# A change to a kernel

A Trainium2 kernel in Tile. Each change is traced through the code before it is run; then its result is given, and at the end why.

## The inputs

From the reference program:

~~~python
D_MODEL = 2048
BATCH = 1
SEQ = 256
DEPTH = 1
CHUNK = 64
Q_BLOCK = 128
FOX_HEADS = 8
FOX_HEAD_DIM = 128
FOX_WIDTH = FOX_HEADS * FOX_HEAD_DIM
CONV_WIDTH = 1024
CONV_K = 3
N_BRANCHES = 2
PLE_DIM = 256
N_GROUPS = 4
EXPERTS_PER_GROUP = 8
N_EXPERTS = N_GROUPS * EXPERTS_PER_GROUP
TOP_K_IN_GROUP = 2
EXPERT_FF = 512
NORM_EPS = 1e-6
IN_COLS = 3 * FOX_WIDTH + FOX_HEADS + 3 * CONV_WIDTH + N_BRANCHES * D_MODEL
kernel_name = "hybrid_fox_shortconv_hiermoe_block"
_drawn_inputs = setup_inputs
def setup_inputs(seed: int = 0) -> dict:
    key = jax.random.key(seed)
    ks = jax.random.split(key, 20)
    f32 = jnp.float32
    D, L = D_MODEL, DEPTH
    nrm = lambda k, shape, fan_in: jax.random.normal(k, shape, f32) * (fan_in ** -0.5)
    gain = lambda k, shape: 1.0 + 0.01 * jax.random.normal(k, shape, f32)
    return {
        "x": jax.random.normal(ks[0], (BATCH, SEQ, D), f32),
        "p": jax.random.normal(ks[1], (DEPTH, BATCH, SEQ, PLE_DIM), f32),
        "g_mix": gain(ks[2], (L, D)),
        "w_in": nrm(ks[3], (L, D, IN_COLS), D),
        "b_f": jax.random.uniform(ks[4], (L, FOX_HEADS), f32, 1.0, 4.0),
        "conv_w": nrm(ks[5], (L, CONV_K, CONV_WIDTH), CONV_K),
        "w_branch_a": nrm(ks[6], (L, FOX_WIDTH, D), FOX_WIDTH),
        "w_branch_b": nrm(ks[7], (L, CONV_WIDTH, D), CONV_WIDTH),
        "w_out": nrm(ks[8], (L, D, D), D),
        "g_ffn": gain(ks[9], (L, D)),
        "w_router_group": nrm(ks[10], (L, D, N_GROUPS), D),
        "b_router_group": 0.01 * jax.random.normal(ks[11], (L, N_GROUPS), f32),
        "w_router_expert": nrm(ks[12], (L, D, N_EXPERTS), D),
        "b_router_expert": 0.01 * jax.random.normal(ks[13], (L, N_EXPERTS), f32),
        "w_gate_up": nrm(ks[14], (L, N_EXPERTS, D, 2 * EXPERT_FF), D),
        "w_down": nrm(ks[15], (L, N_EXPERTS, EXPERT_FF, D), EXPERT_FF),
        "g_ple": gain(ks[16], (L, D)),
        "w_ple_gate": nrm(ks[17], (L, D, D), D),
        "w_ple_proj": nrm(ks[18], (L, PLE_DIM, D), PLE_DIM),
        "g_final": gain(ks[19], (D,)),
    }
def setup_inputs(seed=0):
    import zlib
    import numpy as np
    out = dict(_drawn_inputs(seed))
    spreads = {}
    factors = {'g_mix': 3.024,
     'g_ffn': 4.388,
     'b_router_group': 6.888,
     'b_router_expert': 8.0,
     'g_ple': 8.0,
     'g_final': 5.838}
    for name, (base, spread) in spreads.items():
        noise = np.random.default_rng([zlib.crc32(name.encode()), seed]).standard_normal(out[name].shape)
        drawn = base * np.exp(spread * noise) if base else spread * noise
        out[name] = __import__('jax').numpy.asarray(drawn.astype(out[name].dtype))
    for name, factor in factors.items():
        out[name] = (out[name] * factor).astype(out[name].dtype)
    return out
~~~

## The kernel

This version passes the check below.

~~~python
from contextlib import ExitStack
import concourse.bass as bass
import concourse.tile as tile
from concourse import mybir
from concourse._compat import with_exitstack
F32 = mybir.dt.float32
FR = mybir.dt.float32r
BF = mybir.dt.bfloat16
I32 = mybir.dt.int32
U32 = mybir.dt.uint32
AF = mybir.ActivationFunctionType
OP = mybir.AluOpType
AX = mybir.AxisListType
P = 128
T = 256
NT = 2
D = 2048
KD = D // P
H = 8
FW = 1024
CW = 1024
NG = 4
EPG = 8
NE = 32
FF = 512
PD = 256
CAP = 32
EPS = 1e-6
BIG = 1024.0
NEG = -1.0e30
LOOK = 3
@with_exitstack
def block_kernel(
    ctx: ExitStack,
    tc: tile.TileContext,
    x, p, g_mix, w_in, b_f, conv_w, w_branch_a, w_branch_b, w_out, g_ffn,
    w_router_group, b_router_group, w_router_expert, b_router_expert,
    w_gate_up, w_down, g_ple, w_ple_gate, w_ple_proj, g_final, out,
):
    nc = tc.nc
    V, S, G, PE, SY = nc.vector, nc.scalar, nc.gpsimd, nc.tensor, nc.sync
    const = ctx.enter_context(tc.tile_pool(name="const", bufs=1))
    small = ctx.enter_context(tc.tile_pool(name="small", bufs=2))
    blocks = ctx.enter_context(tc.tile_pool(name="blocks", bufs=1))
    ev = ctx.enter_context(tc.tile_pool(name="ev", bufs=2))
    dram = ctx.enter_context(tc.tile_pool(name="dram", bufs=1, space=bass.MemoryType.DRAM))
    psum = ctx.enter_context(tc.tile_pool(name="psum", bufs=4, space=bass.MemoryType.PSUM))
    ctx.enter_context(tc.manual_schedule())
    uid = [0]
    def nm(s):
        uid[0] += 1
        return f"{s}_{uid[0]}"
    def acc():
        return psum.tile([P, 512], F32, name=nm("acc"), tag="acc")
    def tmp():
        return psum.tile([P, 512], F32, name=nm("tmp"), tag="tmp")
    def blk(b, shape, dt=F32):
        return blocks.tile(shape, dt, name=nm(f"b{b}"), tag=f"b{b}")
    xs = [blk(21 + t, [P, D]) for t in range(NT)]
    xr = x.rearrange("o (t p) d -> p (o t) d", p=P)
    def load_x(c):
        for t in range(NT):
            SY.dma_start(out=xs[t][:, c * 512:(c + 1) * 512], in_=xr[:, t, c * 512:(c + 1) * 512])
    gp = ev.tile([72, P], F32, name="gp", tag="pt")
    SY.dma_start(out=gp[0:16, :], in_=g_mix.rearrange("o (c p) -> (o c) p", p=P))
    S.dma_start(out=gp[16:32, :], in_=g_ffn.rearrange("o (c p) -> (o c) p", p=P))
    S.dma_start(out=gp[32:48, :], in_=g_ple.rearrange("o (c p) -> (o c) p", p=P))
    S.dma_start(out=gp[48:72, :], in_=conv_w.rearrange("o j (c p) -> (o j c) p", p=P))
    load_x(0)
    jp = ev.tile([P, P], I32, name="jp", tag="lg")
    G.iota(jp, pattern=[[1, P]], base=0, channel_multiplier=-1)
    ident = const.tile([P, P], F32, name="ident")
    V.tensor_scalar(ident, jp, 0.0, None, op0=OP.is_equal)
    bfb = const.tile([P, H], F32, name="bfb")
    rb = const.tile([P, NG + NE], F32, name="rb")
    wr = small.tile([P, KD, NG + NE], F32, name="wr", tag="wr", bufs=1)
    gps = tmp()
    PE.transpose(gps[:, 0:72], gp, ident[0:72, 0:72])
    gc = const.tile([P, 72], F32, name="gc")
    V.tensor_copy(gc, gps[:, 0:72])
    ntri = const.tile([P, T], F32, name="ntri")
    V.tensor_scalar(ntri[:, 0:P], jp, 0.0, -1.0, op0=OP.is_ge, op1=OP.mult)
    V.memset(ntri[:, P:T], -1.0)
    mask = const.tile([P, P], F32, name="mask")
    V.tensor_scalar(mask, jp, 0.0, NEG, op0=OP.is_gt, op1=OP.mult)
    strib = const.tile([P, P], BF, name="strib")
    V.tensor_scalar(strib, jp, 0.0, None, op0=OP.is_gt)
    onesb = const.tile([P, P], BF, name="onesb")
    V.memset(onesb, 1.0)
    iof = const.tile([P, NE], F32, name="iof")
    G.iota(iof, pattern=[[1, NE]], base=0, channel_multiplier=0, allow_small_or_imprecise_dtypes=True)
    iob = const.tile([P, CAP], F32, name="iob")
    V.tensor_scalar(iob, iof[:, 0:CAP], -BIG, None, op0=OP.add)
    LG = const.tile([P, NT, 8], F32, name="LG")
    V.memset(LG, NEG)
    def rms(dst, parts):
        n = parts.shape[-1]
        ms = small.tile([P, NT], F32, name=nm("ms"), tag="ms")
        V.reduce_sum(ms, parts, axis=AX.X)
        V.tensor_scalar(ms, ms, 1.0 / D, EPS, op0=OP.mult, op1=OP.add)
        sq = small.tile([P, NT], F32, name=nm("sq"), tag="sq")
        S.activation(sq, ms, AF.Sqrt)
        V.reciprocal(dst, sq)
        t1 = small.tile([P, NT], F32, name=nm("t1"), tag="t1")
        V.tensor_mul(t1, dst, dst)
        V.tensor_mul(t1, t1, ms)
        V.tensor_scalar(t1, t1, -0.5, 1.5, op0=OP.mult, op1=OP.add)
        V.tensor_mul(dst, dst, t1)
    def split(h, l, src, scale=None):
        if scale is None:
            S.activation(h, src, AF.Copy)
            V.tensor_sub(l, src, h.bitcast(F32))
        else:
            S.activation(h, src, AF.Copy, scale=scale)
            V.scalar_tensor_tensor(l, src, scale, h.bitcast(F32), op0=OP.mult, op1=OP.subtract)
    fillers = []
    def pump(n=1):
        while n > 0 and fillers:
            try:
                next(fillers[0])
                n -= 1
            except StopIteration:
                fillers.pop(0)
    def drain():
        while fillers:
            pump()
    def rotate(lst):
        lst.append(lst.pop(0))
        return lst[-1]
    Y4 = 23
    EARLY = [23, 1, 2, 3, 8, 9, 10, 11, 12, 13, 20]
    free = EARLY + [18, 19, 14, 15, 16, 17, 5, 6, 7, 0]
    def rot_blk(shape):
        return blk(rotate(free), shape)
    def retire(*bs):
        for b in bs:
            free.remove(b)
    class Experts:
        def __init__(self, alloc):
            self.alloc = alloc
            self.q = []
            self.n = 0
        def load_to(self, n):
            while self.n < min(n, 12 * NE):
                e, c = divmod(self.n, 12)
                if c < 8:
                    wt = self.alloc([P, 2, 2 * FF])
                    SY.dma_start(out=wt, in_=w_gate_up[0, e, 2 * c * P:(2 * c + 2) * P, :].rearrange(
                        "(k p) n -> p k n", p=P))
                else:
                    wt = self.alloc([P, D])
                    SY.dma_start(out=wt, in_=w_down[0, e, (c - 8) * P:(c - 7) * P, :])
                self.q.append(wt)
                self.n += 1
        def get(self, n):
            self.load_to(n + 1)
            return self.q.pop(0)
    ex1 = Experts(rot_blk)
    class Gemm:
        def __init__(self, spool, load):
            self.sp = spool
            self.load = load
            self.halves = []
            self.ns = 0
            self.nl = 0
            self.i = 0
            self.cur = {}
            self.look = LOOK
        def add(self, src, col, n, ks, acts, evac, before=None):
            cell = {}
            for k in range(0, ks, 2):
                self.halves.append((src, col, n, ks, k, acts, evac, before, cell))
        def load_to(self, j):
            while self.nl < min(j, len(self.halves)):
                src, col, n, ks, k, acts, evac, before, cell = self.halves[self.nl]
                kt = 4 if n > 256 else 8
                if k % kt == 0:
                    w = self.load([P, kt, n])
                    SY.dma_start(out=w, in_=src[0, k * P:(k + kt) * P, col:col + n].rearrange(
                        "(k p) n -> p k n", p=P))
                    cell[k] = w
                self.nl += 1
        def split_to(self, j):
            self.load_to(j)
            while self.ns < min(j, len(self.halves)):
                src, col, n, ks, k, acts, evac, before, cell = self.halves[self.ns]
                kt = 4 if n > 256 else 8
                w = cell[k - k % kt]
                sb = self.sp([P, 2, 2, n])
                split(sb[:, 0], sb[:, 1], w[:, k % kt:k % kt + 2, :])
                self.cur[self.ns] = sb
                self.ns += 1
        def run(self, upto=None, per=1):
            end = len(self.halves) if upto is None else upto
            while self.i < end:
                i = self.i
                src, col, n, ks, k, acts, evac, before, cell = self.halves[i]
                self.split_to(i + 1)
                if k == 0:
                    if before:
                        before()
                    cell["ps"] = [acc() for _ in range(NT)]
                self.split_to(i + 1 + self.look)
                sb = self.cur.pop(i)
                for kk in range(2):
                    for t in range(NT):
                        ah, al = acts(k + kk, t)
                        o = cell["ps"][t][:, 0:n]
                        PE.matmul(o, ah, sb[:, 0, kk, :], start=(k + kk == 0), stop=False)
                        PE.matmul(o, ah, sb[:, 1, kk, :], start=False, stop=False)
                        PE.matmul(o, al, sb[:, 0, kk, :], start=False, stop=(k + kk == ks - 1))
                if k + 2 == ks:
                    evac(cell["ps"])
                self.i += 1
                if src is w_out and 20 in RING and self.nl >= len(self.halves) - 34:
                    RING.remove(20)
                if src is w_out and self.i % 3 == 0:
                    ex1.load_to(min(ex1.n + 1, len(EARLY)))
                pump(per)
    def pairs(h, l):
        return lambda k, t: (h[:, k, t * P:(t + 1) * P], l[:, k, t * P:(t + 1) * P])
    HT_H, HT_L = (0, 1), (2, 3)
    MG = ((4, 5), (6, 7))
    RING = [18, 19, 20]
    SPLIT = [14, 15, 16, 17]
    def ring(shape):
        return blk(rotate(RING), shape)
    def sblk(shape):
        return blk(rotate(SPLIT), shape, FR)
    r1 = const.tile([P, NT], F32, name="r1")
    rq = const.tile([P, NT], F32, name="rq")
    r2 = const.tile([P, NT], F32, name="r2")
    ss1 = const.tile([P, NT, 4], F32, name="ss1")
    ss2 = const.tile([P, NT, 5], F32, name="ss2")
    rps = None
    if True:
        hTh = [blk(b, [P, 8, T], FR) for b in HT_H]
        hTl = [blk(b, [P, 8, T], FR) for b in HT_L]
        def hact(k, t):
            sl = slice(t * P, (t + 1) * P)
            return hTh[k // 8][:, k % 8, sl], hTl[k // 8][:, k % 8, sl]
        g = Gemm(sblk, ring)
        def make_h(c4):
            for c in range(4 * c4, 4 * c4 + 4, 2):
                pv = tmp().rearrange("p (c t) -> p c t", c=2)
                for cc in range(2):
                    for t in range(NT):
                        PE.transpose(pv[:, cc, t * P:(t + 1) * P], xs[t][:, (c + cc) * P:(c + cc + 1) * P], ident)
                for cc in range(2):
                    split(hTh[c // 8][:, c % 8 + cc, :], hTl[c // 8][:, c % 8 + cc, :], pv[:, cc, :], gc[:, c + cc:c + cc + 1])
        qT = blk(4, [P, H, T])
        kT = blk(5, [P, H, T])
        vs = blk(6, [P, NT, FW])
        fs = small.tile([P, NT, H], F32, name="fs", tag="fs", bufs=1)
        ath = blk(8, [P, H, T], FR)
        atl = blk(9, [P, H, T], FR)
        bmh = blk(10, [P, H, T], FR)
        bml = blk(11, [P, H, T], FR)
        def norm1():
            for t in range(NT):
                for c in range(4):
                    jk = ev.tile([P, 512], F32, name=nm("jk"), tag="lg")
                    S.activation(jk, xs[t][:, c * 512:(c + 1) * 512], AF.Square, accum_out=ss1[:, t, c:c + 1])
                    if c % 2:
                        yield
            rms(r1, ss1)
            V.tensor_scalar(rq, r1, float(P) ** -0.5, None, op0=OP.mult)
            yield
        def late_loads():
            for _ in range(6):
                yield
            SY.dma_start(out=bfb, in_=b_f.broadcast_to([P, H]))
            SY.dma_start(out=rb[:, 0:NG], in_=b_router_group.broadcast_to([P, NG]))
            SY.dma_start(out=rb[:, NG:], in_=b_router_expert.broadcast_to([P, NE]))
            SY.dma_start(out=wr[:, :, 0:NG], in_=w_router_group.rearrange("o (k p) c -> p (o k) c", p=P))
            SY.dma_start(out=wr[:, :, NG:], in_=w_router_expert.rearrange("o (k p) c -> p (o k) c", p=P))
            yield
        fillers.append(norm1())
        fillers.append(late_loads())
        def scaled(dst, ps, r, n=512):
            S.activation(dst[:, 0, :], ps[0][:, 0:n], AF.Copy, scale=r[:, 0:1])
            V.tensor_scalar(dst[:, 1, :], ps[1][:, 0:n], r[:, 1:2], None, op0=OP.mult)
        def qk_evac(dst, j, r):
            def f(ps):
                sbt = blk(12, [P, NT, 512])
                scaled(sbt, ps, r)
                def gen():
                    yield
                    for t in range(NT):
                        pt = tmp().rearrange("p (h t) -> p h t", h=4)
                        for h in range(4):
                            PE.transpose(pt[:, h, :], sbt[:, t, h * P:(h + 1) * P], ident)
                        V.tensor_copy(dst[:, 4 * j:4 * j + 4, t * P:(t + 1) * P], pt)
                        yield
                fillers.append(gen())
            return f
        for j in range(2):
            g.add(w_in, j * 512, 512, KD, hact, qk_evac(qT, j, rq))
        for j in range(2):
            g.add(w_in, FW + j * 512, 512, KD, hact, qk_evac(kT, j, r1))
        def attention():
            z = fs
            ab = small.tile([P, NT, H], F32, name="ab", tag="ab", bufs=1)
            V.tensor_scalar(ab, z, -1.0, None, op0=OP.mult)
            V.tensor_tensor(ab, ab, z, op=OP.max)
            yield
            S.activation(ab, ab, AF.Exp, scale=-1.0)
            yield
            yield
            S.activation(ab, ab, AF.Ln, bias=1.0)
            lf = small.tile([P, NT, H], F32, name="lf", tag="lf", bufs=1)
            V.scalar_tensor_tensor(lf, z, 0.0, ab, op0=OP.min, op1=OP.subtract)
            yield
            yield
            cp = tmp()
            PE.matmul(cp[:, 0:H], ntri[:, 0:P], lf[:, 0, :], start=True, stop=True)
            PE.matmul(cp[:, H:2 * H], ntri[:, P:T], lf[:, 0, :], start=True, stop=False)
            PE.matmul(cp[:, H:2 * H], ntri[:, 0:P], lf[:, 1, :], start=False, stop=True)
            cs = small.tile([P, NT, H], F32, name="cs", tag="cs", bufs=1)
            V.tensor_scalar(cs, cp[:, 0:2 * H].rearrange("p (t h) -> p t h", t=NT), -1.0, None, op0=OP.mult)
            yield
            ncB = blk(7, [P, H, T])
            crow = dram.tile([H, T], F32, name="crow")
            ct = tmp()
            PE.matmul(ct[0:H, 0:T], lf[:, 0, :], ntri, start=True, stop=False)
            PE.matmul(ct[0:H, P:T], lf[:, 1, :], ntri[:, 0:P], start=False, stop=True)
            cts = ev.tile([H, T], F32, name="cts", tag="pt")
            V.tensor_copy(cts, ct[0:H, 0:T])
            G.dma_start(out=crow, in_=cts)
            G.dma_start(out=ncB, in_=crow.rearrange("h t -> (h t)").rearrange("(o n) -> o n", o=1).broadcast_to(
                [P, H * T]).rearrange("p (h t) -> p h t", h=H))
            for _ in range(4):
                yield
            for h4 in range(0, H, 4):
                V.tensor_add(ncB[:, h4:h4 + 4, P:T], ncB[:, h4:h4 + 4, P:T],
                             mask[:, None, :].to_broadcast([P, 4, P]))
                yield
            def logits(h):
                pl = tmp()
                PE.matmul(pl[:, 0:P], qT[:, h, 0:P], kT[:, h, 0:P], start=True, stop=True)
                PE.matmul(pl[:, P:P + T], qT[:, h, P:T], kT[:, h, :], start=True, stop=True)
                lg = ev.tile([P, 384], F32, name=nm("lg"), tag="lg")
                V.scalar_tensor_tensor(lg[:, 0:P], pl[:, 0:P], cs[:, 0, h:h + 1], ncB[:, h, 0:P],
                                       op0=OP.add, op1=OP.add)
                V.tensor_add(lg[:, 0:P], lg[:, 0:P], mask)
                V.scalar_tensor_tensor(lg[:, P:384], pl[:, P:384], cs[:, 1, h:h + 1], ncB[:, h, :],
                                       op0=OP.add, op1=OP.add)
                m = small.tile([P, 4], F32, name=nm("m"), tag="m")
                V.reduce_max(m[:, 0:1], lg[:, 0:P], axis=AX.X, negate=True)
                V.reduce_max(m[:, 1:2], lg[:, P:384], axis=AX.X, negate=True)
                S.activation(lg[:, 0:P], lg[:, 0:P], AF.Exp, bias=m[:, 0:1], accum_out=m[:, 2:3])
                S.activation(lg[:, P:384], lg[:, P:384], AF.Exp, bias=m[:, 1:2], accum_out=m[:, 3:4])
                V.reciprocal(m[:, 2:4], m[:, 2:4])
                V.tensor_scalar(lg[:, 0:P], lg[:, 0:P], m[:, 2:3], None, op0=OP.mult)
                V.tensor_scalar(lg[:, P:384], lg[:, P:384], m[:, 3:4], None, op0=OP.mult)
                return lg
            def ptrans(lg):
                pt = tmp()
                for i in range(3):
                    PE.transpose(pt[:, i * P:(i + 1) * P], lg[:, i * P:(i + 1) * P], ident)
                ptb = ev.tile([P, 384], F32, name=nm("pt"), tag="pt")
                S.activation(ptb, pt[:, 0:384], AF.Copy)
                return ptb
            def pv(h, ptb):
                po = tmp()
                PE.matmul(po[:, 0:T], vs[:, 0, h * P:(h + 1) * P], ptb[:, 0:T], start=True, stop=False)
                PE.matmul(po[:, P:T], vs[:, 1, h * P:(h + 1) * P], ptb[:, T:384], start=False, stop=True)
                split(ath[:, h, :], atl[:, h, :], po[:, 0:T])
            lgs, pts = {}, {}
            for s in range(H + 2):
                if s < H:
                    lgs[s] = logits(s)
                    yield
                if 0 <= s - 1 < H:
                    pts[s - 1] = ptrans(lgs.pop(s - 1))
                    yield
                if s >= 2:
                    pv(s - 2, pts.pop(s - 2))
                    yield
        def v_evac(j):
            def f(ps):
                n = 344 if j < 2 else 336
                for t in range(NT):
                    o = vs[:, t, j * 344:j * 344 + n]
                    if t == 0:
                        S.activation(o, ps[t][:, 0:n], AF.Copy, scale=r1[:, t:t + 1])
                    else:
                        V.tensor_scalar(o, ps[t][:, 0:n], r1[:, t:t + 1], None, op0=OP.mult)
                    if j == 2:
                        V.scalar_tensor_tensor(fs[:, t, :], ps[t][:, n:344], r1[:, t:t + 1], bfb,
                                               op0=OP.mult, op1=OP.add)
                if j == 2:
                    fillers.append(attention())
            return f
        for j in range(3):
            g.add(w_in, 2 * FW + j * 344, 344, KD, hact, v_evac(j))
        U0 = 3 * FW + H
        B0 = U0 + CW
        C0 = B0 + CW
        GA = C0 + CW
        GB = GA + D
        conv = {}
        def u_evac(j):
            def f(ps):
                ub = blk(12, [P, 2, NT, 512])
                scaled(ub[:, 0], ps, r1)
                conv["u"] = ub
            return f
        def cg_evac(j):
            def f(ps):
                us = conv["u"][:, 0]
                for t in range(NT):
                    V.scalar_tensor_tensor(us[:, t, :], ps[t], r1[:, t:t + 1], us[:, t, :],
                                           op0=OP.mult, op1=OP.mult)
                zy = blk(13, [P, 2, 4, T])
                zT, yT = zy[:, 0], zy[:, 1]
                conv["y"] = yT
                def gen():
                    yield
                    for t in range(NT):
                        pt = tmp().rearrange("p (h t) -> p h t", h=4)
                        for h in range(4):
                            PE.transpose(pt[:, h, :], us[:, t, h * P:(h + 1) * P], ident)
                        S.activation(zT[:, :, t * P:(t + 1) * P], pt, AF.Copy)
                        yield
                    for c in range(4):
                        w = [gc[:, 48 + 8 * k + 4 * j + c:49 + 8 * k + 4 * j + c] for k in range(3)]
                        V.tensor_scalar(yT[:, c, :], zT[:, c, :], w[2], None, op0=OP.mult)
                        V.scalar_tensor_tensor(yT[:, c, 1:T], zT[:, c, 0:T - 1], w[1], yT[:, c, 1:T],
                                               op0=OP.mult, op1=OP.add)
                        V.scalar_tensor_tensor(yT[:, c, 2:T], zT[:, c, 0:T - 2], w[0], yT[:, c, 2:T],
                                               op0=OP.mult, op1=OP.add)
                        if c % 2:
                            yield
                fillers.insert(0, gen())
            return f
        def bg_evac(j):
            def f(ps):
                sbt = conv["u"][:, 1]
                scaled(sbt, ps, r1)
                yT = conv["y"]
                def gen():
                    yield
                    for t in range(NT):
                        pt = tmp().rearrange("p (h t) -> p h t", h=4)
                        for h in range(4):
                            PE.transpose(pt[:, h, :], sbt[:, t, h * P:(h + 1) * P], ident)
                        sl = slice(t * P, (t + 1) * P)
                        V.tensor_mul(yT[:, :, sl], pt, yT[:, :, sl])
                        split(bmh[:, 4 * j:4 * j + 4, sl], bml[:, 4 * j:4 * j + 4, sl], yT[:, :, sl])
                        yield
                fillers.insert(0, gen())
            return f
        for j in range(2):
            g.add(w_in, U0 + j * 512, 512, KD, hact, u_evac(j))
            g.add(w_in, C0 + j * 512, 512, KD, hact, cg_evac(j))
            g.add(w_in, B0 + j * 512, 512, KD, hact, bg_evac(j))
        merged = {}
        sig = {}
        def gate_evac(which):
            def f(ps):
                if which == "a":
                    sig["t"] = blk(12, [P, 2, NT, 512])
                sg = sig["t"][:, "ab".index(which)]
                for t in range(NT):
                    S.activation(sg[:, t, :], ps[t], AF.Sigmoid, scale=r1[:, t:t + 1])
                sig[which] = sg
            return f
        def a_evac(ps):
            sg = sig["a"]
            for t in range(NT):
                V.tensor_mul(sg[:, t, :], ps[t], sg[:, t, :])
        def b_evac(n):
            def f(ps):
                sa, sb_ = sig["a"], sig["b"]
                for t in range(NT):
                    V.tensor_mul(sb_[:, t, :], ps[t], sb_[:, t, :])
                    V.tensor_add(sa[:, t, :], sa[:, t, :], sb_[:, t, :])
                def gen():
                    yield
                    for t in range(NT):
                        pt = tmp().rearrange("p (h t) -> p h t", h=4)
                        for h in range(4):
                            PE.transpose(pt[:, h, :], sa[:, t, h * P:(h + 1) * P], ident)
                        mh, ml = merged[n // 2]
                        c0 = 4 * (n % 2)
                        split(mh[:, c0:c0 + 4, t * P:(t + 1) * P], ml[:, c0:c0 + 4, t * P:(t + 1) * P], pt)
                        yield
                fillers.insert(0, gen())
            return f
        def alloc_merged():
            drain()
            for i, bb in enumerate(MG):
                merged[i] = tuple(blk(b, [P, H, T], FR) for b in bb)
        aact = pairs(ath, atl)
        bact = pairs(bmh, bml)
        for n in range(4):
            g.add(w_in, GA + n * 512, 512, KD, hact, gate_evac("a"))
            g.add(w_in, GB + n * 512, 512, KD, hact, gate_evac("b"))
            g.add(w_branch_a, n * 512, 512, H, aact, a_evac, alloc_merged if n == 0 else None)
            g.add(w_branch_b, n * 512, 512, H, bact, b_evac(n))
        def mact(k, t):
            mh, ml = merged[k // 8]
            return mh[:, k % 8, t * P:(t + 1) * P], ml[:, k % 8, t * P:(t + 1) * P]
        x1g = {}
        def o_evac(n, col, w):
            def f(ps):
                if n == 4:
                    dum = small.tile([P, 1], F32, name=nm("dum"), tag="dum", bufs=1)
                    S.activation(dum, ss1[:, 0, 0:1], AF.Sqrt)
                sl = slice(col, col + w)
                for t in range(NT):
                    V.tensor_add(xs[t][:, sl], ps[t][:, 0:w], xs[t][:, sl])
                for t in range(NT):
                    jk = ev.tile([P, 512], F32, name=nm("jk"), tag="lg")
                    S.activation(jk[:, 0:w], xs[t][:, sl], AF.Square, accum_out=ss2[:, t, n:n + 1])
                def gen():
                    nonlocal rps
                    if n == 0:
                        rps = tmp()
                        x1g["t"] = blk(0, [P, 2, 4, T])
                    nch, c0 = w // P, col // P
                    xg_ = x1g["t"][:, n % 2, 0:nch]
                    if n < 3:
                        yield
                    for t in range(NT):
                        pt = tmp().rearrange("p (h t) -> p h t", h=4)[:, 0:nch]
                        for h in range(nch):
                            PE.transpose(pt[:, h, :], xs[t][:, (c0 + h) * P:(c0 + h + 1) * P], ident)
                        V.tensor_mul(xg_[:, :, t * P:(t + 1) * P], pt,
                                     gc[:, 16 + c0:16 + c0 + nch].unsqueeze(2).to_broadcast([P, nch, P]))
                        yield
                    for h in range(nch):
                        k = c0 + h
                        PE.matmul(rps[0:NG + NE, 0:T], wr[:, k, :], xg_[:, h, :], start=(k == 0), stop=(k == KD - 1))
                        if h % 2:
                            yield
                fillers.append(gen())
            return f
        for n in range(4):
            if n < 3:
                g.add(w_out, n * 512, 512, KD, mact, o_evac(n, n * 512, 512))
            else:
                for h in range(2):
                    g.add(w_out, n * 512 + h * 256, 256, KD, mact, o_evac(n + h, n * 512 + h * 256, 256))
        g.look = 0
        for c in range(4):
            g.load_to(2 * c + 1)
            if c < 3:
                load_x(c + 1)
            make_h(c)
            if c:
                g.run(2 * c, 0)
            g.split_to(2 * c + 2)
        g.look = LOOK
        pump(3)
        g.run(7, 0)
        pump(3)
        g.run()
        drain()
        rms(r2, ss2)
        lT = ev.tile([NG + NE, T], F32, name="lT", tag="pt")
        V.tensor_copy(lT, rps[0:NG + NE, 0:T])
        pr = tmp()
        for t in range(NT):
            PE.transpose(pr[:, t * 36:(t + 1) * 36], lT[:, t * P:(t + 1) * P], ident[0:36, 0:36])
        LE = small.tile([P, NT, NE], F32, name="LE", tag="LE", bufs=1)
        for t in range(NT):
            V.scalar_tensor_tensor(LG[:, t, 0:NG], pr[:, t * 36:t * 36 + NG], r2[:, t:t + 1], rb[:, 0:NG],
                                   op0=OP.mult, op1=OP.add)
            V.scalar_tensor_tensor(LE[:, t, :], pr[:, t * 36 + NG:(t + 1) * 36], r2[:, t:t + 1], rb[:, NG:],
                                   op0=OP.mult, op1=OP.add)
    gm8 = small.tile([P, NT, 8], F32, name="gm8", tag="gm8", bufs=1)
    gi8 = small.tile([P, NT, 8], U32, name="gi8", tag="gi8", bufs=1)
    for t in range(NT):
        V.max(gm8[:, t, :], LG[:, t, :])
        V.max_index(gi8[:, t, :], gm8[:, t, :], LG[:, t, :])
    gif = small.tile([P, NT, 1], F32, name="gif", tag="gif", bufs=1)
    V.tensor_copy(gif, gi8[:, :, 0:1])
    pen = small.tile([P, NT, NG], F32, name="pen", tag="pen", bufs=1)
    V.tensor_tensor(pen, iof[:, None, 0:NG].to_broadcast([P, NT, NG]), gif.to_broadcast([P, NT, NG]),
                    op=OP.not_equal)
    for t in range(NT):
        lv = LE[:, t, :].rearrange("p (g e) -> p g e", g=NG)
        V.scalar_tensor_tensor(lv, pen[:, t, :].unsqueeze(2).to_broadcast([P, NG, EPG]), NEG, lv,
                               op0=OP.mult, op1=OP.add)
    v8 = small.tile([P, NT, 8], F32, name="v8", tag="v8", bufs=1)
    i8 = small.tile([P, NT, 8], U32, name="i8", tag="i8", bufs=1)
    for t in range(NT):
        V.max(v8[:, t, :], LE[:, t, :])
        V.max_index(i8[:, t, :], v8[:, t, :], LE[:, t, :])
    i2 = small.tile([P, NT, 2], F32, name="i2", tag="i2", bufs=1)
    V.tensor_copy(i2, i8[:, :, 0:2])
    M1 = small.tile([P, NT, NE], F32, name="M1", tag="M1", bufs=1)
    M2 = small.tile([P, NT, NE], F32, name="M2", tag="M2", bufs=1)
    Mb = small.tile([P, NT, NE], BF, name="Mb", tag="Mb", bufs=1)
    for k, M in ((0, M1), (1, M2)):
        V.tensor_tensor(M, iof[:, None, :].to_broadcast([P, NT, NE]),
                        i2[:, :, k:k + 1].to_broadcast([P, NT, NE]), op=OP.is_equal)
    V.tensor_add(Mb, M1, M2)
    pp_ = tmp()
    PE.matmul(pp_[:, 0:NE], strib, Mb[:, 0, :], start=True, stop=True)
    PE.matmul(pp_[:, NE:2 * NE], onesb, Mb[:, 0, :], start=True, stop=False)
    PE.matmul(pp_[:, NE:2 * NE], strib, Mb[:, 1, :], start=False, stop=True)
    pos = const.tile([P, NT, NE], F32, name="pos")
    V.scalar_tensor_tensor(pos, Mb, -BIG, pp_[:, 0:2 * NE].rearrange("p (t e) -> p t e", t=NT),
                           op0=OP.mult, op1=OP.add)
    nri = const.tile([P, 1], I32, name="nri")
    def counts():
        cn = tmp()
        for t in range(NT):
            PE.matmul(cn[:, 0:NE], onesb, Mb[:, t, :], start=(t == 0), stop=(t == 1))
        mx = small.tile([P, 1], F32, name="mx", tag="mx", bufs=1)
        V.reduce_max(mx, cn[:, 0:NE], axis=AX.X)
        ge = small.tile([P, 8], F32, name="ge", tag="ge", bufs=1)
        V.tensor_scalar(ge, iof[:, 0:8], float(CAP), mx[:, 0:1], op0=OP.mult, op1=OP.is_lt)
        nrf = small.tile([P, 1], F32, name="nrf", tag="nrf", bufs=1)
        V.reduce_sum(nrf, ge, axis=AX.X)
        V.tensor_copy(nri, nrf)
    iob4 = iob[:, None, :].to_broadcast([P, 4, CAP])
    Wt = const.tile([P, NT, NE], F32, name="Wt")
    def weights():
        gm = small.tile([P, NT], F32, name="gm", tag="gm", bufs=1)
        V.tensor_scalar(gm, gm8[:, :, 0], -1.0, None, op0=OP.mult)
        vm = small.tile([P, NT], F32, name="vm", tag="vm", bufs=1)
        V.tensor_scalar(vm, v8[:, :, 0], -1.0, None, op0=OP.mult)
        sm = small.tile([P, NT, 2], F32, name="sm", tag="sm", bufs=1)
        eg = small.tile([P, NT, 8], F32, name="eg", tag="eg", bufs=1)
        ee = small.tile([P, NT, NE], F32, name="ee", tag="ee", bufs=1)
        pk = small.tile([P, NT, 2], F32, name="pk", tag="pk", bufs=1)
        for t in range(NT):
            S.activation(eg[:, t, :], LG[:, t, :], AF.Exp, bias=gm[:, t:t + 1], accum_out=sm[:, t, 0:1])
            S.activation(ee[:, t, :], LE[:, t, :], AF.Exp, bias=vm[:, t:t + 1], accum_out=sm[:, t, 1:2])
            S.activation(pk[:, t, :], v8[:, t, 0:2], AF.Exp, bias=vm[:, t:t + 1])
        V.reciprocal(sm, sm)
        V.tensor_tensor(pk, pk, sm[:, :, 1:2].to_broadcast([P, NT, 2]), op=OP.mult)
        den = small.tile([P, NT, 1], F32, name="den", tag="den", bufs=1)
        V.reduce_sum(den, pk, axis=AX.X)
        V.reciprocal(den, den)
        V.tensor_tensor(pk, pk, sm[:, :, 0:1].to_broadcast([P, NT, 2]), op=OP.mult)
        V.tensor_tensor(pk, pk, den.to_broadcast([P, NT, 2]), op=OP.mult)
        for t in range(NT):
            V.tensor_scalar(Wt[:, t, :], M1[:, t, :], pk[:, t, 0:1], None, op0=OP.mult)
            V.scalar_tensor_tensor(Wt[:, t, :], M2[:, t, :], pk[:, t, 1:2], Wt[:, t, :], op0=OP.mult, op1=OP.add)
    x2 = [None, None]
    def quad_sel(q):
        SS = ev.tile([P, 2, NT, 4, CAP], F32, name=nm("SS"), tag="lg")
        for t in range(NT):
            for e in range(4):
                V.tensor_scalar(SS[:, 1, t, e, :], iob, pos[:, t, 4 * q + e:4 * q + e + 1], r2[:, t:t + 1],
                                op0=OP.is_equal, op1=OP.mult)
        return SS
    def gather(xg, Sr, c4):
        ps = tmp().rearrange("p (c s) -> p c s", c=4)
        for c in range(4):
            k = 4 * c4 + c
            for t in range(NT):
                PE.matmul(ps[:, c, :], xs[t][:, k * P:(k + 1) * P], Sr[:, t].rearrange("p e s -> p (e s)"),
                          start=(t == 0), stop=(t == 1))
        V.tensor_mul(xg[:, 4 * c4:4 * c4 + 4, :], ps,
                     gc[:, 16 + 4 * c4:20 + 4 * c4].unsqueeze(2).to_broadcast([P, 4, P]))
    def quad_wsel(Sq, SwT, q):
        ps = tmp()
        for t in range(NT):
            V.tensor_tensor(Sq[:, t], pos[:, t, 4 * q:4 * q + 4].unsqueeze(2).to_broadcast([P, 4, CAP]), iob4,
                            op=OP.is_equal)
            V.tensor_tensor(Sq[:, t], Sq[:, t], Wt[:, t, 4 * q:4 * q + 4].unsqueeze(2).to_broadcast([P, 4, CAP]),
                            op=OP.mult)
            PE.transpose(ps[:, t * P:(t + 1) * P], Sq[:, t].rearrange("p e s -> p (e s)"), ident)
        V.tensor_copy(SwT, ps[:, 0:T])
        return SwT
    def gate_up(e, i, xg, c, gu, ex):
        wt = ex.get(12 * e + c)
        for kk in range(2):
            k = 2 * c + kk
            wv = wt[:, kk, :].rearrange("p (a b) -> p a b", a=2)
            for j in range(4):
                PE.matmul(gu[32 * j:32 * j + 32, 0:2 * P], xg[:, k, CAP * i:CAP * i + CAP],
                          wv[:, :, P * j:P * j + P], start=(k == 0), stop=(k == KD - 1), tile_position=(0, 32 * j))
    def hidden(gu):
        hh = ev.tile([P, 2, P], F32, name=nm("hh"), tag="pt")
        sg, hT = hh[:, 0], hh[:, 1]
        S.activation(sg, gu[:, 0:P], AF.Sigmoid)
        V.tensor_mul(sg, gu[:, 0:P], sg)
        V.tensor_mul(sg, gu[:, P:2 * P], sg)
        ph = tmp()
        PE.transpose(ph[:, 0:P], sg, ident)
        S.activation(hT, ph[:, 0:P], AF.Copy)
        return hT
    def down(e, i, hT, y4, ex):
        py = [acc(), acc()]
        for f in range(4):
            wt = ex.get(12 * e + 8 + f)
            for c in range(4):
                PE.matmul(py[c % 2][32 * c:32 * c + 32, :], hT[:, 32 * f:32 * f + 32], wt[:, 512 * c:512 * c + 512],
                          start=(f == 0), stop=(f == 3), tile_position=(0, 32 * c))
        for c in range(4):
            o = y4[CAP * i:CAP * i + CAP, 512 * c:512 * c + 512]
            if c % 2 == 0:
                S.activation(o, py[0][32 * c:32 * c + 32, :], AF.Copy)
            else:
                V.tensor_copy(o, py[1][32 * c:32 * c + 32, :])
    def combine(SwT, y4, base, extra=None):
        for c in range(4):
            sl = slice(512 * c, 512 * c + 512)
            for t in range(NT):
                ps = acc()
                PE.matmul(ps, SwT[:, t * P:(t + 1) * P], y4[:, sl], start=True, stop=True)
                V.tensor_add(x2[t][:, sl], ps, base[t][:, sl])
            if extra:
                extra(c)
    ss3 = const.tile([P, NT, 4], F32, name="ss3")
    ss4 = const.tile([P, NT, 5], F32, name="ss4")
    r3 = const.tile([P, NT], F32, name="r3")
    r4 = const.tile([P, NT], F32, name="r4")
    ppl = []
    tail = {}
    def ple_load():
        retire(12, 13)
        psb = blk(13, [P, NT, PD])
        SY.dma_start(out=psb, in_=p.rearrange("l o (t p) c -> p (l o t) c", p=P))
        tail["psb"] = psb
    def ple_proj():
        pTt = small.tile([P, 2, T], F32, name="pTt", tag="wr", bufs=1)
        for t in range(NT):
            pt = tmp()
            for c in range(2):
                PE.transpose(pt[:, c * P:(c + 1) * P], tail["psb"][:, t, c * P:(c + 1) * P], ident)
            V.tensor_copy(pTt[:, :, t * P:(t + 1) * P], pt[:, 0:2 * P].rearrange("p (c t) -> p c t", c=2))
        ws = []
        for c in range(2):
            wt = rot_blk([P, D])
            SY.dma_start(out=wt, in_=w_ple_proj[0, c * P:(c + 1) * P, :])
            ws.append(wt)
        for t in range(NT):
            ppl.append(blk(12 + t, [P, D]))
            for n in range(4):
                ps = acc()
                for c in range(2):
                    PE.matmul(ps, pTt[:, c, t * P:(t + 1) * P], ws[c][:, 512 * n:512 * n + 512],
                              start=(c == 0), stop=(c == 1))
                S.activation(ppl[t][:, 512 * n:512 * n + 512], ps, AF.Copy)
    def y4_tile(ex, initial):
        if initial:
            ex.load_to(12)
            retire(Y4)
        return blk(Y4, [P, D])
    def experts(ex, first, extra=None):
        for q in range(8):
            SS = quad_sel(q)
            Sq, Sr = SS[:, 0], SS[:, 1]
            xg = blk(4, [P, KD, P])
            y4 = None
            SwT = None
            for i in range(4):
                e = 4 * q + i
                if first and e == 1:
                    ex.load_to(len(free) + 1)
                    retire(0, 1)
                if first and e == 27:
                    ple_load()
                if first and e == 30:
                    retire(14, 15, 16, 17, 5, 6, 18, 19, 20)
                gu = acc()
                for c in range(8):
                    if i == 0 and c % 2 == 0:
                        gather(xg, Sr, c // 2)
                    gate_up(e, i, xg, c, gu, ex)
                hT = hidden(gu)
                if first and q == 7 and i == 1:
                    ple_proj()
                if y4 is None:
                    y4 = y4_tile(ex, first and q == 0)
                down(e, i, hT, y4, ex)
                if i == 0:
                    if first and q == 0:
                        counts()
                        weights()
                    SwT = quad_wsel(Sq, SS[:, 1].rearrange("p t e s -> p (t e s)"), q)
            if first and q == 0:
                x2[:] = [blk(t, [P, D]) for t in range(NT)]
                combine(SwT, y4, xs)
            else:
                combine(SwT, y4, x2, extra if first and q == 7 else None)
    xT = {}
    def xact(k, t):
        xh, xl = xT[k // 8]
        return xh[:, k % 8, t * P:(t + 1) * P], xl[:, k % 8, t * P:(t + 1) * P]
    PG = [2, 3, 8, 9, 10, 11, 7]
    g2 = Gemm(sblk, lambda sh: blk(rotate(PG), sh))
    def p_evac(n, col, w):
        def f(ps):
            if n == 0:
                drain()
            sl = slice(col, col + w)
            sgs = []
            for t in range(NT):
                sg = ev.tile([P, 512], F32, name=nm("sgp"), tag="lg")[:, 0:w]
                S.activation(sg, ps[t][:, 0:w], AF.Sigmoid, scale=r3[:, t:t + 1])
                sgs.append(sg)
            if n == 4:
                dum = small.tile([P, 1], F32, name=nm("dum"), tag="dum", bufs=1)
                S.activation(dum, ss3[:, 0, 0:1], AF.Sqrt)
            for t in range(NT):
                V.tensor_mul(sgs[t], sgs[t], ppl[t][:, sl])
                V.tensor_add(x2[t][:, sl], x2[t][:, sl], sgs[t])
                S.activation(sgs[t], x2[t][:, sl], AF.Square, accum_out=ss4[:, t, n:n + 1])
            for t in range(NT):
                V.tensor_mul(x2[t][:, sl], x2[t][:, sl], tail["gfb"][:, sl])
        return f
    for n in range(4):
        if n < 3:
            g2.add(w_ple_gate, n * 512, 512, KD, xact, p_evac(n, n * 512, 512))
        else:
            for h in range(2):
                g2.add(w_ple_gate, n * 512 + h * 256, 256, KD, xact, p_evac(n + h, n * 512 + h * 256, 256))
    def before_loop(c):
        if c == 0:
            g2.load_to(6)
        if c < 3:
            g2.split_to(c + 1)
    experts(ex1, True, before_loop)
    tail["gfb"] = blk(6, [P, D])
    S.dma_start(out=tail["gfb"], in_=g_final.rearrange("(o d) -> o d", o=1).broadcast_to([P, D]))
    nr = nc.values_load(nri[0:1, 0:1], min_val=1, max_val=8)
    with tc.For_i(1, nr, 1):
        V.tensor_scalar(pos, pos, -float(CAP), None, op0=OP.add)
        experts(Experts(ring), False)
    PG += RING
    for i in range(2):
        xT[i] = (blk((4, Y4)[i], [P, 8, T], FR), blk(21 + i, [P, 8, T], FR))
    def ple_in(c4):
        for c in range(4 * c4, 4 * c4 + 4, 2):
            pv = tmp().rearrange("p (c t) -> p c t", c=2)
            for cc in range(2):
                for t in range(NT):
                    PE.transpose(pv[:, cc, t * P:(t + 1) * P], x2[t][:, (c + cc) * P:(c + cc + 1) * P], ident)
            for cc in range(2):
                xh, xl = xT[(c + cc) // 8]
                split(xh[:, (c + cc) % 8, :], xl[:, (c + cc) % 8, :], pv[:, cc, :], gc[:, 32 + c + cc:33 + c + cc])
    def norm3():
        for c4 in range(4):
            for t in range(NT):
                sl = slice(c4 * 512, (c4 + 1) * 512)
                jk = ev.tile([P, 512], F32, name=nm("jk"), tag="lg")
                S.activation(jk, x2[t][:, sl], AF.Square, accum_out=ss3[:, t, c4:c4 + 1])
                yield
        rms(r3, ss3)
        yield
    fillers.append(norm3())
    for c4 in range(4):
        ple_in(c4)
        if c4:
            g2.run(2 * c4, 2 if c4 < 3 else 1)
    g2.run()
    rms(r4, ss4)
    orr = out.rearrange("o (t p) d -> p (o t) d", p=P)
    for h in range(4):
        for t in range(NT):
            sl = slice(h * 512, (h + 1) * 512)
            if t == 0:
                S.activation(x2[t][:, sl], x2[t][:, sl], AF.Copy, scale=r4[:, t:t + 1])
            else:
                V.tensor_scalar(x2[t][:, sl], x2[t][:, sl], r4[:, t:t + 1], None, op0=OP.mult)
            SY.dma_start(out=orr[:, t, sl], in_=x2[t][:, sl])
_INS = ["x", "p", "g_mix", "w_in", "b_f", "conv_w", "w_branch_a", "w_branch_b", "w_out", "g_ffn",
        "w_router_group", "b_router_group", "w_router_expert", "b_router_expert",
        "w_gate_up", "w_down", "g_ple", "w_ple_gate", "w_ple_proj", "g_final"]
def kernel(**inputs):
    import numpy as _np
    import concourse.bacc as _bacc
    import concourse.tile as _tile
    from concourse import mybir as _mybir
    from concourse.bass_utils import run_bass_kernel_spmd as _run
    nc = _bacc.Bacc("TRN2", target_bir_lowering=False, num_devices=1)
    arrays, args = {}, []
    for name in _INS:
        a = _np.ascontiguousarray(inputs[name])
        arrays[f"in_{name}_dram"] = a
        args.append(nc.dram_tensor(f"in_{name}_dram", a.shape, _mybir.dt.from_np(a.dtype), kind="ExternalInput").ap())
    args.append(nc.dram_tensor("out_0_dram", (1, T, D), _mybir.dt.float32, kind="ExternalOutput").ap())
    with _tile.TileContext(nc) as tc:
        block_kernel(tc, *args)
    r = _run(nc, [arrays], core_ids=[0])
    return r.results[0]["out_0_dram"]
~~~

## The check

Each version is built for the chip and then run in the instruction-level simulator with its race detector on. The run must end, and the outputs must be finite and agree with the reference within bounds. A version can fail by a data race, a semaphore race, a deadlock, NaN or inf, wrong values, a read of memory that it has not written, or a refusal by the build. The simulator fills memory that was never written with NaN and refuses most reads of bytes that still belong to an earlier tile. Tile gives a tile its slot at its first write; tiles of one tag take their slots in the order in which the code first writes them, while other ready work may be reordered; a deadlock over slots is found when the kernel is built.

## Change 1, to the kernel above

~~~diff
--- before.py
+++ after.py
@@ -700,15 +700,12 @@
                 S.activation(o, py[0][32 * c:32 * c + 32, :], AF.Copy)
             else:
                 V.tensor_copy(o, py[1][32 * c:32 * c + 32, :])
-    def combine(SwT, y4, base, extra=None):
-        for c in range(4):
-            sl = slice(512 * c, 512 * c + 512)
-            for t in range(NT):
-                ps = acc()
-                PE.matmul(ps, SwT[:, t * P:(t + 1) * P], y4[:, sl], start=True, stop=True)
-                V.tensor_add(x2[t][:, sl], ps, base[t][:, sl])
-            if extra:
-                extra(c)
+    def combine(SwT, y4, base, c):
+        sl = slice(512 * c, 512 * c + 512)
+        for t in range(NT):
+            ps = acc()
+            PE.matmul(ps, SwT[:, t * P:(t + 1) * P], y4[:, sl], start=True, stop=True)
+            V.tensor_add(x2[t][:, sl], ps, base[t][:, sl])
     ss3 = const.tile([P, NT, 4], F32, name="ss3")
     ss4 = const.tile([P, NT, 5], F32, name="ss4")
     r3 = const.tile([P, NT], F32, name="r3")
@@ -740,12 +737,12 @@
                     PE.matmul(ps, pTt[:, c, t * P:(t + 1) * P], ws[c][:, 512 * n:512 * n + 512],
                               start=(c == 0), stop=(c == 1))
                 S.activation(ppl[t][:, 512 * n:512 * n + 512], ps, AF.Copy)
-    def y4_tile(ex, initial):
+    def y4_tile(ex, yb, initial):
         if initial:
             ex.load_to(12)
             retire(Y4)
-        return blk(Y4, [P, D])
-    def experts(ex, first, extra=None):
+        return blk(yb, [P, D])
+    def experts(ex, first, yb):
         for q in range(8):
             SS = quad_sel(q)
             Sq, Sr = SS[:, 0], SS[:, 1]
@@ -759,8 +756,10 @@
                     retire(0, 1)
                 if first and e == 27:
                     ple_load()
+                if first and e == 27:
+                    retire(20)
                 if first and e == 30:
-                    retire(14, 15, 16, 17, 5, 6, 18, 19, 20)
+                    retire(14, 15, 16, 17, 5, 6, 18, 19)
                 gu = acc()
                 for c in range(8):
                     if i == 0 and c % 2 == 0:
@@ -770,18 +769,20 @@
                 if first and q == 7 and i == 1:
                     ple_proj()
                 if y4 is None:
-                    y4 = y4_tile(ex, first and q == 0)
+                    y4 = y4_tile(ex, yb, first and q == 0)
                 down(e, i, hT, y4, ex)
                 if i == 0:
                     if first and q == 0:
                         counts()
                         weights()
-                    SwT = quad_wsel(Sq, SS[:, 1].rearrange("p t e s -> p (t e s)"), q)
+                    SwT = blk(20, [P, T]) if first and q == 7 else SS[:, 1].rearrange("p t e s -> p (t e s)")
+                    quad_wsel(Sq, SwT, q)
             if first and q == 0:
                 x2[:] = [blk(t, [P, D]) for t in range(NT)]
-                combine(SwT, y4, xs)
-            else:
-                combine(SwT, y4, x2, extra if first and q == 7 else None)
+            if first and q == 7:
+                return SwT, y4
+            for c in range(4):
+                combine(SwT, y4, xs if first and q == 0 else x2, c)
     xT = {}
     def xact(k, t):
         xh, xl = xT[k // 8]
@@ -814,21 +815,17 @@
         else:
             for h in range(2):
                 g2.add(w_ple_gate, n * 512 + h * 256, 256, KD, xact, p_evac(n + h, n * 512 + h * 256, 256))
-    def before_loop(c):
-        if c == 0:
-            g2.load_to(6)
-        if c < 3:
-            g2.split_to(c + 1)
-    experts(ex1, True, before_loop)
+    SwT7, y7 = experts(ex1, True, Y4)
+    g2.load_to(2)
     tail["gfb"] = blk(6, [P, D])
     S.dma_start(out=tail["gfb"], in_=g_final.rearrange("(o d) -> o d", o=1).broadcast_to([P, D]))
     nr = nc.values_load(nri[0:1, 0:1], min_val=1, max_val=8)
     with tc.For_i(1, nr, 1):
         V.tensor_scalar(pos, pos, -float(CAP), None, op0=OP.add)
-        experts(Experts(ring), False)
+        experts(Experts(ring), False, 14)
     PG += RING
     for i in range(2):
-        xT[i] = (blk((4, Y4)[i], [P, 8, T], FR), blk(21 + i, [P, 8, T], FR))
+        xT[i] = (blk((4, 5)[i], [P, 8, T], FR), blk(21 + i, [P, 8, T], FR))
     def ple_in(c4):
         for c in range(4 * c4, 4 * c4 + 4, 2):
             pv = tmp().rearrange("p (c t) -> p c t", c=2)
@@ -848,10 +845,14 @@
         rms(r3, ss3)
         yield
     fillers.append(norm3())
+    combine(SwT7, y7, x2, 0)
     for c4 in range(4):
+        if c4 < 3:
+            combine(SwT7, y7, x2, c4 + 1)
+        g2.split_to(2 * c4 + 2)
         ple_in(c4)
         if c4:
-            g2.run(2 * c4, 2 if c4 < 3 else 1)
+            g2.run(2 * c4, 2)
     g2.run()
     rms(r4, ss4)
     orr = out.rearrange("o (t p) d -> p (o t) d", p=P)
~~~

### Trace

1. Hunks in order.
   - `combine` now does one 512-column chunk `c` per call, using two `acc` PSUM tiles; the `extra` hook is gone.
   - `y4_tile` takes a tag number `yb`.
   - `experts` takes `yb`. `retire(20)` moves from e==30 to e==27.
   - On the first pass with q==7, `SwT` is `blk(20, [P, T])`, and `experts` returns `SwT, y4` before combining.
   - `before_loop` is removed; `g2.load_to(2)` replaces it.
   - The loop's y4 goes to tag b14.
   - `xT[0]` and `xT[1]` take b4 and b5 in place of b4 and b23.
   - The tail runs `combine(SwT7, y7, x2, ...)` chunk by chunk, adds `g2.split_to(2 * c4 + 2)`, and uses pump count 2 throughout.

2. Does `combine` still cover everything? For q=0 on the first pass, `x2[:]` is set to b0 and b1, the return is not taken, and chunks 0..3 run with base `xs`. Middle quads use base `x2`. For q=7 the return skips the loop. After the For_i, `combine(SwT7, y7, x2, 0)` runs, then c4=0,1,2 give chunks 1,2,3. Each chunk is added exactly once. Only the order of the additions changes, by fp32 rounding.

3. Is b20 free when SwT7 is first written? `free` begins with 20 inside EARLY, so `retire(20)` at e=27 finds it, and e=30 no longer names it, so no `list.remove` error arises. Could a weight loaded into b20 still await use at e=28? The only lookaheads are the 11 early loads, `load_to(12)` and `load_to(len(free)+1)` at e=1: `free` has lost only 23, so it holds 20 entries and n reaches 21. From index 21 on, `get(n)` loads just before use, so the queue is empty between gets. At e=28, i=0, after `down`, every b20 weight has had its matmuls issued earlier in program order. The write `V.tensor_copy(SwT, ps[:, 0:T])` waits for that release, with no cycle.

4. Does anything take b20 between e=28 and the tail? `rot_blk` cannot, since 20 has left `free`. The loop's `ring` draws on RING, initially [18, 19, 20]. `RING.remove(20)` fires in `Gemm.run` for `w_out` when `self.nl >= len(self.halves) - 34`; `w_out` contributes 5*8 = 40 halves, and `nl` reaches the end of the list, so it fires. RING is [18, 19] in the loop and in `PG += RING`. SwT7 survives to the tail on a tag nobody else writes.

5. y7 lives in b23 across the loop. The loop passes 14, and `y4_tile(ex, 14, False)` does not load or retire. The old xT use of b23 is replaced by b5. Is b5 idle? Its ex1 weights end with `retire(14, 15, 16, 17, 5, 6, 18, 19)` at e=30, and the tail's gfb takes b6. All earlier b5 tiles (kT, merged, weights) are read before that. Shape `[P, 8, T]` is 8 KiB, as is a weight tile, so no tag grows.

6. Is b14 in conflict with `g2`'s SPLIT [14..17]? Before the loop, `g2.load_to(2)` only loads: half 0 (k=0, kt=4) takes one tile in b2, and half 1 (k=2) takes none. No split tile exists before the loop, so y4 in b14 meets only ex1 weights already consumed. In the loop b14 is written eight times per trip, each after the previous quad's `combine` reads it. All 128 partitions by 2048 columns are filled: i gives partitions 32i..32i+31, c gives four 512 ranges.

7. b2, loaded before the loop, was last an ex1 or ple weight, all read before that point. After e=30 `free` is the seven tags 2, 3, 8, 9, 10, 11 and 7, the same set as PG; the loop uses none of them.

8. Split slots in the tail. c4=0: `split_to(2)` fills 14 and 15. c4=1: `split_to(4)` fills 16 and 17. Now four are live, with nothing consumed. Then `run(2, 2)`: at i=0, `split_to(0+1+3)` adds nothing, and the matmuls consume half 0. At i=1, `split_to(5)` reuses 14, whose readers are already issued. c4=2: `split_to(6)` reuses 15 after half 1; `run(4)` at i=3 splits half 6 into 16 after half 2. c4=3: `split_to(8)` uses 17 after half 3. Each reuse follows its last reader in program order, so no wait points forward.

9. Are the activations ready? `run(2*c4)` covers halves below 2*c4, that is k below 4*c4, and `ple_in(0..c4)` has produced k up to 4*c4+3. `ple_in(c4)` needs x2 chunk c4, combined one step earlier.

10. Could `norm3` read x2 too early? It reads chunk by chunk, yielding after each t. At c4=1 two halves with two pumps each give four steps: chunks 0 and 1. Chunk 2 is already combined by then. At c4=2 four steps give chunks 2 and 3; `combine(..., 3)` was called at the start of that trip. At c4=3, `rms(r3, ss3)` runs. `p_evac(0)` after half 7 drains, so `r3` exists first. `p_evac` overwrites x2 only after those reads.

11. PSUM `acc` has four slots. Column 0 of `g2` holds two from half 0 (c4=1) until half 7. `combine(3)` at c4=2 needs two more, and its adds into x2 depend on nothing of `g2`. Even in strict rotation: chunk 0 takes slots 0,1, chunk 1 takes 2,3, chunk 2 takes 0,1, `g2` takes 2,3, chunk 3 takes 0,1. Column 1 then waits for column 0's evacuation, already issued. Matmul output is 512 fp32, one bank, with `start=True`, so `has_written` is cleared as the Trainium skill's PSUM page asks.

12. Operand legality: SwT7 is fp32 SBUF, sliced `[:, t*P:(t+1)*P]` as stationary against fp32 `y4[:, sl]`, the same types as before. In `quad_wsel` it is copied whole from 256 written PSUM columns. The loop changes `pos` by `-float(CAP)`, yet SwT7 was computed beforehand, so it keeps first-round routing.

13. xs in b21 and b22 are read by the loop's `gather`; `xT` is written there only after the loop. xT in b4 follows the last xg. Both orders are tracked tile releases.

14. Weighing: no step left a fault open. The riskiest new access is the tail's read of SwT7 and y7 after a loop that rewrites several scratch tags; it is closed by `RING.remove(20)` and by `experts(Experts(ring), False, 14)`. A remaining doubt is slot handling across the loop, but ppl in b12 and b13 crosses it under the same tracking. The forecast is a pass.

Verdict before the run: it passes the check (chance of passing: 90 in 100).

### Result

The version passed the check.

## Why change 1 passed

A near version deadlocked:

~~~text
DeadlockException: Deadlock detected!
Tile SS_1261_9331 (needed by I-9318, BassTileLoopBlock from kernel.py::820) is waiting for a slot of tag 'lg' of pool 'ev' (bufs=2); only 1 of that tag's slots is held (by SS_1169_8722), but this control-flow block can't start until as many are free as its body uses.
If the tiles on a line above must be live at the same time, raise bufs= for their tag or give some of them another tag.
  line 880, in kernel: with _tile.TileContext(nc) as tc:
~~~

From that version to this one:

~~~diff
--- before.py
+++ after.py
@@ -757,6 +757,8 @@
                 if first and e == 27:
                     ple_load()
+                if first and e == 27:
+                    retire(20)
                 if first and e == 30:
-                    retire(14, 15, 16, 17, 5, 6, 18, 19, 20)
+                    retire(14, 15, 16, 17, 5, 6, 18, 19)
                 gu = acc()
                 for c in range(8):
@@ -774,5 +776,6 @@
                         counts()
                         weights()
-                    SwT = quad_wsel(Sq, SS[:, 1].rearrange("p t e s -> p (t e s)"), q)
+                    SwT = blk(20, [P, T]) if first and q == 7 else SS[:, 1].rearrange("p t e s -> p (t e s)")
+                    quad_wsel(Sq, SwT, q)
             if first and q == 0:
                 x2[:] = [blk(t, [P, D]) for t in range(NT)]
~~~

The riskiest point is SwT7, which is built at q == 7 before `tc.For_i(1, nr, 1)` and first read after it, in `combine(SwT7, y7, x2, 0)`. Its slot therefore stays held across the whole loop.

The loop body calls `quad_sel`, which allocates `SS` under tag "lg" of pool ev (bufs=2). In the near version the q == 7 `SwT` was the view `SS[:, 1]`, so that `SS` stayed live. The message says SS_1261 waits for "lg", that one slot is held by SS_1169 (the first pass's q == 7 `SS`: counting the `nm` calls in the code gives 92 from it to the loop's first `SS`, and 1261 - 1169 = 92), and that the block cannot start until as many slots are free as its body uses. SS_1169 is released only after the combines behind the loop, so the wait closes on itself. The deciding rule, a control-flow block needs its body's slots free at entry, comes from the message. Tile finds this while building, so nothing reaches a chip.

`SwT = blk(20, [P, T]) if first and q == 7` puts the result in b20, and `SS` is released before the loop. `retire(20)` at e == 27 keeps expert weights out of b20, and `RING.remove(20)` keeps it from the loop's `ring`. Likewise y7 holds b23 while the loop uses b14. The kernel before the change combined q == 7 before the loop, so neither tile crossed it.

The trace in hindsight. The forecast was right. Step 4 decided it, with "SwT7 survives to the tail on a tag nobody else writes"; steps 5 and 6 do the same for b23 and b14. The gap is that no step names tag "lg" or says why leaving `SwT` in `SS` would hang, which is the very point of the `blk(20, [P, T])` line.

Recounted: 40 `w_out` halves, 21 entries in `free` and 20 after retiring 23, seven tags left after e == 30, and the split slots 14 to 17.

The doubt in step 14, "slot handling across the loop", is settled for the build and the simulator by the pass. No step guessed at left-out lines.

To carry over. When a read is moved from before a Tile loop to after it, list every tile that stays live across the loop and that its body does not use, following views back to their base tile, and check that its tag leaves the loop body as many slots as it uses.
